# A change to a kernel

A Trainium2 kernel in Tile. Each change is traced through the code before it is run; then its result is given, and at the end why.

## The inputs

From the reference program:

~~~python
D_MODEL = 1024
BATCH = 1
SEQ = 256
DEPTH = 2
DEC_BATCH = 1
DEC_SEQ = 1024
PAST_LEN = 256
GRID_W = 64
N_EVEN = (DEPTH + 1) // 2
N_ODD = DEPTH // 2
EPS = 1e-6
ROPE_BASE = 10000.0
NEG_INF = -1e30
Q_BLOCK = 128
A_HEADS = 16
A_KV_HEADS = 4
A_HEAD_DIM = 64
A_WIDTH = A_HEADS * A_HEAD_DIM
A_KV_WIDTH = A_KV_HEADS * A_HEAD_DIM
WINDOW = 128
BLOCK = 128
B_HEADS = 4
B_HEAD_DIM = 256
B_WIDTH = B_HEADS * B_HEAD_DIM
B_CHUNK = 64
B_CONV = 3
C_HEADS = 16
C_NOPE = 64
C_ROPE = 32
C_VDIM = 64
C_Q_RANK = 384
C_KV_RANK = 256
C_WIDTH = C_HEADS * C_VDIM
AB_SIZES = [A_WIDTH, A_KV_WIDTH, A_KV_WIDTH, A_WIDTH, B_WIDTH, B_WIDTH, B_WIDTH, B_WIDTH, B_WIDTH, 4 * B_HEADS]
AB_IN = sum(AB_SIZES)
AB_SPLITS = [sum(AB_SIZES[:i + 1]) for i in range(len(AB_SIZES) - 1)]
C_SIZES = [C_Q_RANK, C_KV_RANK, C_ROPE, C_WIDTH]
C_IN = sum(C_SIZES)
C_SPLITS = [sum(C_SIZES[:i + 1]) for i in range(len(C_SIZES) - 1)]
kernel_name = "hybrid_dit_swa_mlstm_mla_step"
F32 = jnp.float32
~~~

The reference program's inputs, by name, type and shape:

~~~text
x_prompt: float32 [1, 256, 1024]
x_sample: float32 [1, 1024, 1024]
cache_a_k: float32 [1, 1, 256, 4, 64]
cache_a_v: float32 [1, 1, 256, 4, 64]
state_b_mem: float32 [1, 1, 2, 4, 256, 256]
state_b_norm: float32 [1, 1, 2, 4, 256]
state_b_max: float32 [1, 1, 2, 4]
cache_c_kv: float32 [1, 1, 256, 256]
cache_c_krope: float32 [1, 1, 256, 32]
c: float32 [1, 1024]
c_ctx: float32 [1024]
norm_g: float32 [2, 1024]
w_mod: float32 [2, 1024, 3072]
b_mod: float32 [2, 3072]
w_in_ab: float32 [1, 1024, 7696]
sink_a: float32 [1, 16]
conv_b: float32 [1, 3, 2048]
gate_bias_b: float32 [1, 16]
norm_b: float32 [1, 1024]
w_out_ab: float32 [1, 2048, 1024]
w_in_c: float32 [1, 1024, 1696]
q_norm_c: float32 [1, 384]
w_qb_c: float32 [1, 384, 1536]
kv_norm_c: float32 [1, 256]
w_kvb_c: float32 [1, 256, 2048]
w_out_c: float32 [1, 1024, 1024]
final_norm: float32 [1024]
~~~

## The kernel

This version passes the check below. Parts that the changes do not touch are left out, as marked.

~~~python
import itertools
from contextlib import ExitStack
from functools import partial
import numpy as np
import concourse.bass as bass
import concourse.tile as tile
from concourse import mybir
F32 = mybir.dt.float32
F32R = mybir.dt.float32r
BF16 = mybir.dt.bfloat16
AF = mybir.ActivationFunctionType
ALU = mybir.AluOpType
# ... lines 13 to 15 left out
D = 1024
TS = 1024
TP = 256
T = TS + TP
PAST = 256
NT = T // 128
KD = D // 128
# ... lines 23 to 66 left out
class Kern:
    def __init__(self, tc, I, O, dbg):
        self.tc, self.nc, self.I, self.O, self.dbg = tc, tc.nc, I, O, dbg
# ... lines 70 to 74 left out
    def later(self, f, n=1):
        if self.flow:
            self.flow.later(f, n)
        else:
            f()
    def sc(self, pool, shape, dt, tag, bufs=2):
        return self.t(pool, shape, dt, *(("scr", RING) if pool is self.ring else (tag, bufs)))
    def nm(self, s):
        self.uid += 1
        return f"{s}_{self.uid}"
    def mm(self, out, lhsT, rhs, start, stop):
        return self.nc.tensor.matmul(out, lhsT, rhs, start=start, stop=stop)
# ... lines 87 to 89 left out
    def t(self, pool, shape, dt, tag, bufs=None):
        return pool.tile(shape, dt, tag=tag, name=self.nm(tag), **({"bufs": bufs} if bufs else {}))
    def set_psum(self, **banks):
        for p in getattr(self, "psum", {}).values():
            p.release()
        self.psum = {k: self.tc.alloc_tile_pool(name=self.nm("ps" + k), bufs=n, space=PSUM, reuse_waits="tile")
# ... lines 96 to 100 left out
    def ps(self):
        return self.bank("mm" if "mm" in self.psum else "S")
# ... lines 103 to 108 left out
    def dma(self, out, in_):
        f = lambda a: a.bitcast(F32) if a.dtype == F32R else a
        self.nc.sync.dma_start(f(out), f(in_))
    def dma_act(self, out, in_):
        self.nc.scalar.dma_start(out, in_)
def body(tc, I, O, dbg=None, stop_at=None):
    K = Kern(tc, I, O, dbg)
    with ExitStack() as ctx:
        K.const = ctx.enter_context(tc.tile_pool(name="const", bufs=1))
        K.dram = ctx.enter_context(tc.tile_pool(name="dram", bufs=1, space=DRAM))
        K.left = lambda n: tc.alloc_tile_pool(name=n, bufs=1, side="left", reuse_waits="tile")
        K.right = lambda n: tc.alloc_tile_pool(name=n, bufs=1, side="right", reuse_waits="tile")
        K.set_psum(S=6, T=2)
# ... lines 122 to 125 left out
def pipelined(gens, ahead):
    waiting = []
    for g in gens:
        for use in g:
            waiting.append(use)
            if len(waiting) > ahead:
                waiting.pop(0)()
# ... lines 133 to 135 left out
class Flow:
    def __init__(self):
        self.now, self.due = 0, {}
    def later(self, f, n):
        self.due.setdefault(self.now + n, []).append(f)
# ... lines 141 to 151 left out
    K.small = small
    K.ident = small[:, 0, :]
    K.mbf = c.tile([128, 3, 128], BF16, tag="mbf", name="mbf")
# ... lines 155 to 159 left out
    K.vpad = unit[:, 1:5].rearrange("p (a e) -> p a e", a=2)
    K.sel = [unit[:, 1:3], unit[:, 0:2]]
    K.mhalf = c.tile([128, 1], F32, tag="mhalf", name="mhalf")
    nc.vector.memset(K.mhalf, -0.5)
def setup_cond(K, sp):
    nc, c = K.nc, K.const
    K.condT = c.tile([128, 16], F32, tag="condT", name="condT")
# ... lines 167 to 172 left out
    ps = K.ps()
# ... lines 174 to 177 left out
    K.gcol = c.tile([128, 16], F32, tag="gcol", name="gcol")
    ps = K.ps()
# ... lines 180 to 183 left out
    K.bcol = sp.tile([128, 16], F32, tag="bcol", name="bcol")
    ps = K.ps()
# ... lines 186 to 188 left out
    K.modd = [K.t(K.dram, [2, 3 * D], F32, f"modd{l}") for l in range(2)]
    K.A = [None, None]
    K.Bm = [None, None]
# ... lines 192 to 199 left out
def mod_start(K, pool, k, ws):
    nc, l, c = K.nc, 0, K.const
    if k == 0:
        K.A[l], K.Bm[l] = [c.tile([128, 2, 8], F32, tag=f"{n}{l}", name=f"{n}{l}") for n in "AB"]
    ps = K.ps()
    for i in range(2):
        for j in range(KD):
            K.mm(ps[0:2, i * 128:(i + 1) * 128], K.condT[:, j:16:8], ws[i][:, j, :], j == 0, j == KD - 1)
    rows = K.t(pool, [2, 256], F32, "mrow", 3)
    nc.scalar.mul(rows, ps[0:2, 0:256], 0.5)
    def columns():
# ... lines 211 to 213 left out
        nc.vector.tensor_scalar(K.Bm[l][:, :, k], pc[:, 0:2], K.bcol[:, k:k + 1], None, ALU.add)
        nc.vector.tensor_scalar(K.A[l][:, :, k], pc[:, 2:4], K.bcol[:, 8 + k:9 + k], K.gcol[:, k:k + 1],
                                ALU.add, ALU.mult)
    return columns
def mod_ab(K, l, mv):
# ... lines 219 to 221 left out
    for cd in range(2):
        nc.vector.tensor_copy(B[:, cd, :], mv[:, cd, 0, :])
        nc.vector.scalar_tensor_tensor(A[:, cd, :], mv[:, cd, 1, :], 1.0, K.gcol[:, l * 8:(l + 1) * 8],
                                       ALU.add, ALU.mult)
    K.A[l], K.Bm[l] = A, B
def mod_steps(K, p, blocks, ahead, width=512):
    nc = K.nc
    parts = [(l, f, k) for l, f in blocks for k in range(KD)]
    asked = []
    def ask():
        if parts:
            l, f, k = parts.pop(0)
            w = K.t(p, [128, width], F32, "mw", ahead)
            K.dma(w, K.I["w_mod"][l, k * 128:(k + 1) * 128, f:f + width])
            asked.append(w)
    def total(l, f, acc):
        ps = K.ps()
        for cd in range(2):
            K.mm(ps[0:2, 0:width], K.sel[cd], acc[:, cd], cd == 0, cd == 1)
        bm = K.t(p, [2, width], F32, "bmod", 1)
        K.dma(bm, K.I["b_mod"][l:l + 1, f:f + width].to_broadcast([2, width]))
        nc.vector.scalar_tensor_tensor(bm, ps[0:2, 0:width], 0.5, bm, ALU.mult, ALU.add)
        K.dma(K.modd[l][:, f:f + width], bm)
    for _ in range(ahead):
        ask()
    late = None
    for l, f in blocks:
        acc = K.t(p, [128, 2, width], F32, "macc", 2)
        for k in range(KD):
            w = asked.pop(0)
            for cd in range(2):
                c = K.condT[:, cd * KD + k:cd * KD + k + 1]
                if k == 0:
                    nc.vector.tensor_scalar(acc[:, cd], w, c, None, ALU.mult)
                else:
                    nc.vector.scalar_tensor_tensor(acc[:, cd], w, c, acc[:, cd], ALU.mult, ALU.add)
            ask()
            if late and k == 5:
                late()
                late = None
            yield
# ... lines 263 to 268 stand in the diff
        self.src, self.w, self.wf, self.when, self.asked = K.I[src][0], [], [], [], 0
    def ask(self):
        K, F, a = self.K, sum(n for _, n in self.cols), 2 * self.asked
        wf = K.t(self.wp, [128, 2, self.width], F32, "wf", 2)[:, :, 0:F]
        o = 0
        for c0, n in self.cols:
            K.dma(wf[:, :, o:o + n], self.src[a * 128:(a + 2) * 128, c0:c0 + n].rearrange("(k p) f -> p k f", p=128))
            o += n
        self.asked += 1
        self.wf.append(wf)
    def split(self):
        K, F, wf = self.K, sum(n for _, n in self.cols), self.wf.pop(0)
        for k in range(2):
# ... lines 282 to 284 left out
            self.w.append((wh, wl))
    def load(self):
        while len(self.w) < KD:
            if self.asked < KD // 2 and len(self.wf) < 2:
                self.ask()
            else:
                self.split()
    def run(self):
        units = self.fn(self.w)
        if self.K.pairs:
            for half in range(2):
                for u in units[0:2]:
                    u.products(half, 2)
                    yield u.cost / 2
            units = units[2:]
        for u in units:
            n = u.cost if self.K.pairs else 2 * u.cost
            for i in range(n):
                u.products(i, n)
                yield u.cost / n
class Unit:
    def __init__(self, K, w, fs, F, h, l, done, across):
        self.K, self.w, self.fs, self.F, self.h, self.l, self.done, self.across = K, w, fs, F, h, l, done, across
        self.n = F if across else h.shape[2]
        self.cost = 2 if self.n == 512 else 1
    def products(self, part, n):
        K = self.K
        if not part:
            self.ps = K.ps()
        for k in range(part * KD // n, (part + 1) * KD // n):
            a, b = [t[:, self.fs:self.fs + self.F] for t in self.w[k]]
            h, l = self.h[:, k, :], self.l[:, k, :]
            for i, (x, y) in enumerate(((h, a), (h, b), (l, a)) if self.across else ((a, h), (a, l), (b, h))):
                K.mm(self.ps[0:128, 0:self.n], x, y, k + i == 0, k == KD - 1 and i == 2)
        if part == n - 1:
            self.done(self.ps)
            K.filled = K.flow and K.flow.now
def unit_T(K, w, fs, ci, done):
    return Unit(K, w, fs, 128, K.hTh[ci], K.hTl[ci], done, False)
def unit_N(K, w, F, tt, done):
    ci, i = chunk_of(tt)
    s = slice(i * 128, (i + 1) * 128)
    return Unit(K, w, 0, F, K.hTh[ci][:, :, s], K.hTl[ci][:, :, s], done, True)
def weave(main, n, side, total, lag=0):
    spent = 0
    for i in range(n):
        next(main, None)
        while spent * n < (i + 1 - lag) * total:
            spent += next(side, total)
    for _ in side:
        pass
class Dense:
    def __init__(self, blocks):
        self.blocks, self.mods, self.t = blocks, iter(()), -3
    def run(self, *args):
        for _ in self.stream(*args):
            pass
    def stream(self, n, step=0):
        for _ in range(n):
            b = self.blocks.pop(0)
            b.load()
            if self.blocks:
                self.blocks[0].load()
            for cost in b.run():
                self.t += cost if step else 0
                while step and self.t >= step:
                    next(self.mods, None)
                    self.t -= step
                yield cost
    def units(self, n):
        for _ in range(n):
# ... lines 356 to 368 left out
def mod_cols(K, l, sp):
    nc = K.nc
    rows = K.t(sp, [32, 128], F32, "modrow", 1)
    for a in range(2):
        K.dma(rows[a * 16:(a + 1) * 16, :], K.modd[l][a, 0:2 * D].rearrange("(k p) -> k p", p=128))
    ps = K.psT()
    K.tr(ps[:, 0:32], rows)
    mc = K.t(sp, [128, 32], F32, "modc", 1)
    nc.vector.tensor_copy(mc, ps[:, 0:32])
    mod_ab(K, l, mc.rearrange("p (c a k) -> p c a k", c=2, a=2))
def gate_rows(K, p, l):
    return [gate_row(K, p, l, cd, f"gate{cd}") for cd in range(2)]
def gate_row(K, p, l, cd, tag="gate"):
# ... lines 382 to 391 left out
def hT_chunk(K, l, ci, xs_tiles, tmp_pool):
    nc = K.nc
    tok0, N = CHUNKS[ci]
    cd = 0 if ci < 2 else 1
    A, B = K.A[l], K.Bm[l]
    for k in range(KD):
        ps = K.psT()
# ... lines 399 to 408 left out
        ps = K.psT()
# ... lines 410 to 416 left out
def xT_mod(K, l, ci, k, t):
    nc = K.nc
    cd = 0 if ci < 2 else 1
# ... lines 420 to 423 left out
def norm_x(K, pool, x, bufs=5):
# ... lines 425 to 439 left out
def rope(K, pool, ps, P, tok0, N, tab, rot, eng=None):
# ... lines 441 to 448 left out
def split_out(K, pool, src, P, N, scale, dh, dl, eng=None):
# ... lines 450 to 461 left out
def rope_split(K, pool, ps, t0, N, scale, dh, dl):
# ... lines 463 to 467 left out
    def first():
        nc.vector.tensor_mul(t, ps[:, 0:N], tab[:, 0, t0:t0 + N])
        K.later(add)
    def add():
        nc.vector.tensor_add(t, t, s)
        split = partial(split_to, K, pool, t, 128, N, scale, dh, dl)
        K.later(split) if K.spread else split()
    K.later(first) if K.spread else first()
def split_to(K, pool, src, P, N, scale, dh, dl, l=None):
# ... lines 477 to 489 left out
    K.later(store)
# ... lines 491 to 497 left out
def silu2_out(K, pool, ps, N, dst, tag="sz_th"):
# ... lines 499 to 501 left out
    nc.vector.scalar_tensor_tensor(th, th, 1.0, ps[:, 0:N], ALU.add, ALU.mult)
    K.later(lambda: K.dma(dst, th if len(dst.shape) == 2 else th.rearrange("p (c t) -> p c t", t=128)))
def layer_ab(K):
    nc, I = K.nc, K.I
    left, right = K.left, K.right
# ... lines 507 to 512 left out
    d["aT"] = [dram([KD, 128, 128], F32, f"aT{t}") for t in range(NT)]
    d["bT"] = [dram([KD, 128, 128], F32, f"bT{t}") for t in range(NT)]
    d["in"] = [dram([NT, 128, 1028], F32, f"in{h}") for h in range(4)]
    d["st"] = [dram([NT, 128, 1024], F32, f"st{h}") for h in range(4)]
    d["sd"] = [dram([NT, 128, 256], F32R, f"sd{h}") for h in range(4)]
    d["g"] = dram([4, NT, 2, 3, 128], F32, "grow")
    K.hTh, K.hTl = [], []
    hp = right("hT0")
    for ci, (t0, N) in enumerate(CHUNKS):
        K.hTh.append(hp.tile([128, KD, N], F32R, tag=f"hh{ci}", name=f"hTh{ci}"))
        K.hTl.append(hp.tile([128, KD, N], F32R, tag=f"hl{ci}", name=f"hTl{ci}"))
    wp = K.wp = right("w0")
    sp = left("start")
    setup_cond(K, sp)
    def load_x(tt):
        x = K.t(sp, [128, D], F32, "xin", 6)
        K.dma(x, x_src(K, tt))
        ss = K.t(sp, [128, 1], F32, "xss", 4)
        jk = K.t(sp, [128, D], BF16, "xjk", 1)
        nc.scalar.activation(jk, x, AF.Square, accum_out=ss)
        r = rstd_of(K, sp, ss, D, EPS, "xr")
# ... lines 534 to 540 stand in the diff
    done, ready, late = [], [], []
    def start_x(tt):
        x = load_x(tt)
        ci, i = chunk_of(tt)
        def rest():
            xT_tile(K, x, xT[ci][:, :, i * 128:(i + 1) * 128])
            if i == CHUNKS[ci][1] // 128 - 1:
                ready.append(ci)
                for j in done:
                    xT_mod(K, 0, ci, j, xT[ci][:, j, :])
        return rest
    def start_mod(k):
        ws = mod_load(K, sp, k)
        fin = mod_start(K, sp, k, ws)
        def rest():
            fin()
            done.append(k)
# ... lines 558 to 560 left out
    xs, ks = iter(range(NT)), iter(range(KD))
    for n, a in enumerate("mxmxmxmxmxmxmxmxxx"):
        late.append(start_x(next(xs)) if a == "x" else start_mod(next(ks)))
        if n == 12:
            blocks[0].load()
        if len(late) > 2:
            late.pop(0)()
    for f in late:
        f()
    sp.release()
    gp = left("gates")
    tp = right("scr")
    K.ring = tp
    K.cvp = right("conv")
    for h in range(4):
        blocks += b_proj(K, wp, tp, h)
# ... lines 577 to 593 stand in the diff
    w = I["w_out_ab"][0]
    opened = []
    def release():
        for pool in (K.rpool, tp, wp, hp):
            pool.release()
        K.ring = None
        p = right("wo1")
        opened.append(p)
        wt = load_wout(K, p, w, [8, 9, 10, 11, 12, 13, 14, 15, 0, 1])
        gate = gate_rows(K, p, 0)
        steps = out_steps(K, p, Attention.ORDER, wt, lambda tt: gate[0 if tt < 8 else 1], lambda tt: x_src(K, tt),
                          lambda tt: ((d["bT"][tt], 0, 5), (d["bT"][tt], 5, 8, d["aT"][tt], 0, 2)), lambda tt: K.y1[tt])
        next(steps)
        return steps
    K.set_psum(S=3, mm=3, T=2)
    bp = left("mls")
# ... lines 610 to 616 stand in the diff
        K.set_psum(D=2, mm=3, V=1)
        ap = left("att")
        a_sinks(K, ap)
        steps = beside_attention(K, ap, dense, release)
    K.flow = None
# ... lines 622 to 627 stand in the diff
    opened.pop().release()
    hp = K.hp1 = right("hT1")
    K.hTh, K.hTl = [], []
    for ci, (t0, N) in enumerate(CHUNKS):
        K.hTh.append(hp.tile([128, KD, N], F32R, tag=f"hh{ci}", name=f"h1Th{ci}"))
        K.hTl.append(hp.tile([128, KD, N], F32R, tag=f"hl{ci}", name=f"h1Tl{ci}"))
    wp = K.w1 = right("w1")
    sp = right("cst")
    K.cblocks = c_blocks(K)
    K.cblocks[0].load()
    xst = []
    for tt in range(NT):
# ... lines 640 to 643 left out
        xst.append(norm_x(K, sp, y, 4))
# ... lines 645 to 648 left out
    sp.release()
    p.release()
def load_wout(K, p, src, ks):
    nc = K.nc
    K.wbufs = 2 * len(ks) + (1 if len(ks) == 6 else 2)
# ... lines 654 to 658 left out
    def begin(i, wf):
        out.append([K.t(p, [128, D], F32R, "w", K.wbufs) for _ in range(2)])
        if K.flow:
            split(i, wf, 0)
            K.later(partial(split, i, wf, 1))
        else:
            split(i, wf)
    for i, k in enumerate(ks):
        wf = K.t(p, [128, D], F32, "w", K.wbufs)
        def ask(i=i, k=k, wf=wf):
            K.dma(wf, src[k * 128:(k + 1) * 128, :])
            K.later(partial(begin, i, wf), 4)
        K.later(ask, 1 + 3 * i)
    return out
def out_tile(K, p, srcs, wt, gate, res, nk, each=None, xb=1, fast=False):
    nc = K.nc
    x = K.t(p, [128, D], F32, "o_x", xb)
    K.dma(x, res)
    y = K.t(p, [128, D], F32, "w", K.wbufs)
    parts = []
# ... lines 679 to 694 left out
        ps = K.ps()
# ... lines 696 to 704 left out
def a_values(K, gt, wt):
    nc, I, d, tp = K.nc, K.I, K.d, K.tp
    def done(tt, ps):
# ... lines 708 to 719 left out
def a_keys(K, wt):
    nc, I, d, tp = K.nc, K.I, K.d, K.tp
# ... lines 722 to 731 left out
    def out(pt, j):
        ko = K.sc(tp, [128, 512], F32, "rp_s")[:, 0:256].rearrange("p (a f) -> p a f", a=2)
        nc.vector.tensor_copy(ko, pt[:, 0:256].rearrange("p (a f) -> p a f", a=2))
        K.later(lambda: K.dma(
            K.O["new_cache_a_k"][0, 0, :, 2 * j:2 * j + 2, :].rearrange("(a p) g d -> p a (g d)", p=128), ko))
# ... lines 737 to 747 left out
    def done(j, ci, ps):
# ... lines 749 to 758 left out
    K.sink = ap.tile([128, 16], F32, tag="sink", name="sink")
# ... lines 760 to 763 left out
        split_to(K, K.tp, ps, 128, N, None, dh, dl, l=K.sc(K.tp, [128, 512], F32R, "so_l"))
# ... lines 765 to 775 left out
class Attention:
    ORDER = (0, 1, 2, 8, 3, 4, 5, 9, 6, 7)
    LEAD = 12
    def __init__(self, K, ap):
        self.K, self.ap = K, ap
# ... lines 781 to 784 left out
        self.use, self.score, self.ask = {}, {}, {}
# ... lines 786 to 797 left out
        at = lambda tick, f: self.ask.setdefault(tick, []).append(f)
# ... lines 799 to 812 left out
        for t, nm in zip(self.kk, ("kh", "kl")):
# ... lines 814 to 818 left out
    def run(self, pump, extra):
        K, flow = self.K, self.K.flow
        for i in range(self.end + 5):
            flow.now += 1
            pump(flow.now)
            for f in self.ask.get(i, ()):
                f()
            if i - 2 in self.score:
                G, h = self.score[i - 2]
                if h % 2:
                    G.normal(h // 2)
            if i - 1 in self.score:
                G, h = self.score[i - 1]
                G.peak(h)
            if i in self.use:
                G, k = self.use[i]
                G.turn(k)
                G.split(k)
            if i - 1 in self.use:
                G, k = self.use[i - 1]
                if k:
                    G.weighted(k)
                if k == len(G.kbs) - 1:
                    G.out()
            if i - 1 in self.score:
                G, h = self.score[i - 1]
                G.exp(h)
            flow.step()
            extra(i)
            if i - 1 in self.use:
                G, k = self.use[i - 1]
                if not k:
                    G.weighted(k)
            if i in self.score:
                G, h = self.score[i]
                G.scores(h)
class Group:
# ... lines 856 to 867 left out
        self.P, self.D = {}, {}
    def load(self):
        K, d, g, b = self.A.K, self.A.K.d, self.g, self.b
        self.q = K.t(self.A.ap, [128, 4, 128], F32R, "att_q", 2)
        for half, nm in enumerate(("qh", "ql")):
            K.dma(self.q[half * 64:half * 64 + 64], d[nm][g][:, b * 128:(b + 1) * 128].rearrange("(h d) t -> d h t", d=64))
    def load_gate(self):
        K, d, g, b = self.A.K, self.A.K.d, self.g, self.b
# ... lines 876 to 878 left out
        K, (kh, kl), b, off, c0 = self.A.K, self.A.kk, self.b, self.off, self.c0
# ... lines 880 to 890 left out
    def peak(self, h):
        K, ap, S = self.A.K, self.A.ap, self.D[h]
        if h % 2 == 0:
            P = K.t(ap, [128, 2, 648], F32, "att_p", 5) if self.b < 8 else K.t(ap, [128, 2, 264], F32, "att_pp", 2)
# ... lines 895 to 899 left out
    def exp(self, h):
        P, nm, den = self.P[h // 2]
# ... lines 902 to 904 left out
    def normal(self, pr):
        P, _, den = self.P[pr]
        nc = self.A.K.nc
        nc.vector.reciprocal(den, den)
        for i in range(2):
            pv = P[:, i, 0:self.w]
            nc.gpsimd.tensor_scalar(pv, pv, den[:, i:i + 1], 1.0, ALU.mult, ALU.mult)
    def turn(self, k):
        K, o = self.A.K, k * 128
# ... lines 914 to 917 left out
        K, ap = self.A.K, self.A.ap
# ... lines 919 to 923 left out
        K, kb = self.A.K, self.kbs[k]
# ... lines 925 to 929 left out
    def out(self):
        K, nc, sz = self.A.K, self.A.K.nc, self.sz
        v = self.av.rearrange("p (j r t) -> p j r t", j=2, r=2)
        o = K.t(self.A.ap, [128, 2, 128], F32, "att_o", 2)
        nc.scalar.mul(o[0:64], v[64:128, :, 0, :], 0.5)
        nc.scalar.mul(o[64:128], v[0:64, :, 1, :], 0.5)
        nc.vector.scalar_tensor_tensor(o[0:64], v[0:64, :, 0, :], 0.5, o[0:64], ALU.mult, ALU.add)
        nc.vector.scalar_tensor_tensor(o[64:128], v[64:128, :, 1, :], 0.5, o[64:128], ALU.mult, ALU.add)
        def gated():
            nc.gpsimd.tensor_mul(o, o, sz)
            K.later(lambda: K.dma(K.d["aT"][self.b][2 * self.g:2 * self.g + 2].rearrange("j p t -> p j t"), o))
        K.later(gated)
def beside_attention(K, ap, dense, release):
    A = Attention(K, ap)
    units, spent, steps, left = dense.units(1), 0, None, 160
    lead = A.LEAD + 1
    n = lead + 4
    def extra(i):
# ... lines 948 to 950 left out
        if i == n:
            steps = release()
# ... lines 953 to 958 left out
def out_steps(K, p, tts, wt, gate, res, srcs, dst, nk=5):
    nc, tts = K.nc, list(tts)
    T = [dict(tt=tt, a={}, s={}) for tt in tts]
# ... lines 962 to 999 left out
        ps = [None, None]
# ... lines 1001 to 1014 left out
def gates(K, pp, gp, gt):
    nc, I = K.nc, K.I
    cw = gp.tile([48, 128], F32, tag="cwr", name="cwr")
    K.dma(cw, I["conv_b"][0].rearrange("j (k p) -> (j k) p", p=128))
    K.cw = pp.tile([128, 3, 16], F32, tag="cw", name="cw")
    ps = K.psT()
    K.tr(ps[:, 0:48], cw)
    pv = ps[:, 0:48].rearrange("p (j k) -> p j k", j=3)
# ... lines 1023 to 1026 left out
    K.nb = pp.tile([128, 8], F32, tag="nb", name="nb")
    ps = K.psT()
# ... lines 1029 to 1032 left out
    K.n0 = pp.tile([128, 2, 4, 2, 2], F32, tag="n0", name="n0")
    K.n1 = pp.tile([128, 2, 4, 2], F32, tag="n1", name="n1")
    nc.vector.memset(K.n0, 0.0)
    ps = K.psT()
# ... lines 1037 to 1086 left out
    B = gp.tile([36, T], F32, tag="gB", name="gB")
    M = gp.tile([36, T], F32, tag="gM", name="gM")
# ... lines 1089 to 1091 left out
    nc.vector.tensor_tensor_scan(B[f, :], rst[f, :], LF[f, :], 0.0, ALU.mult, ALU.add)
    nc.vector.tensor_tensor_scan(B[b, ::-1], rst[b, ::-1], LF[b, ::-1], 0.0, ALU.mult, ALU.add)
    for lo, hi, ini in ((0, TS, True), (TS, T, False)):
        for rows, rev in ((f, False), (b, True)):
# ... lines 1096 to 1098 left out
            nc.vector.tensor_tensor_scan(v[0], v[1], v[2], m0[rows, :] if ini else 0.0, ALU.add, ALU.max)
# ... lines 1100 to 1102 left out
    mp = gp.tile([36, NT], F32, tag="mp", name="mp")
    mn = gp.tile([36, NT], F32, tag="mn", name="mn")
    bl = gp.tile([36, NT], F32, tag="bl", name="bl")
    for X in (mp, mn, bl):
# ... lines 1107 to 1113 left out
    nc.vector.tensor_copy(mp[f, 1:8], mn[f, 0:7])
    nc.vector.tensor_copy(mp[f, 0:1], m0[f, :])
    nc.vector.tensor_copy(mp[f, 9:10], mn[f, 8:9])
    nc.vector.tensor_copy(mp[b, 0:7], mn[b, 1:8])
    nc.vector.tensor_copy(mp[b, 7:8], m0[b, :])
    nc.vector.tensor_copy(mp[b, 8:9], mn[b, 9:10])
# ... lines 1120 to 1123 left out
    bc = lambda X: X.unsqueeze(2).to_broadcast([36, NT, 128])
    r3 = lambda X: X.rearrange("p (c t) -> p c t", t=128)
    nc.vector.tensor_add(r3(wi), r3(u), bc(mp))
    nc.scalar.activation(wi, wi, AF.Exp)
    dl = gp.tile([36, NT], F32, tag="dl", name="dl")
# ... lines 1129 to 1131 left out
    nc.vector.tensor_add(dl, dl, mp)
# ... lines 1133 to 1135 left out
    d["w0"] = K.t(K.dram, [36, NT], F32, "w0row")
    r4 = lambda X, dr: X[32 * dr:32 * dr + 4, :].rearrange("h (c t) -> h c t", t=128)
    for dr in range(2):
        K.dma(d["g"][:, :, dr, 0, :], r4(u, 1 - dr))
        K.dma(d["g"][:, :, dr, 1, :], r4(u, dr))
        K.dma(d["g"][:, :, dr, 2, :], r4(wi, dr))
    K.dma(d["w0"], dl)
    K.w0 = pp.tile([128, 2, 4, NT], F32, tag="w0b", name="w0b")
    for a in range(2):
        K.dma(K.w0[:, a], d["w0"][32 * a:32 * a + 4, :].rearrange("h c -> (h c)").unsqueeze(0)
                          .to_broadcast([128, 4 * NT]).rearrange("p (h c) -> p h c", h=4))
# ... lines 1147 to 1157 stand in the diff
    def qk_block(qk, wt):
        pre = [[], []]
        return [unit_T(K, wt, j * 128, ci, lambda ps, ci=ci, j=j: K.later(partial(taken, pre[j], ps, ci, qk, j)))
                for j in range(2) for ci in range(3)]
    def taken(pre, ps, ci, qk, j):
        N = CHUNKS[ci][1]
        p = K.sc(tp, [128, 516], F32, "cpre")
        pre.append(p)
# ... lines 1166 to 1168 left out
        else:
            nc.vector.tensor_copy(pre[0][:, 513:514], ps[:, 0:1])
            nc.vector.tensor_copy(p[:, 0:1], pre[0][:, 512:513])
            K.later(partial(conv, pre[0], 0, qk, j))
        if ci:
            nc.vector.memset(p[:, N + 1:N + 2], 0.0)
            K.later(partial(conv, p, ci, qk, j), 3 - ci)
    def conv(p, ci, qk, j):
# ... lines 1177 to 1180 left out
        def taps():
            nc.vector.scalar_tensor_tensor(x, p[:, 0:N], cw[:, 0:1], x, ALU.mult, ALU.add)
            nc.vector.scalar_tensor_tensor(x, p[:, 2:N + 2], cw[:, 2:3], x, ALU.mult, ALU.add)
            th = K.sc(tp, [128, 512], F32, "cth")[:, 0:N]
            nc.scalar.activation(th, x, AF.Tanh, scale=1.0 if qk == 0 else 16.0)
            K.later(lambda: silu(th))
        def silu(th):
            nc.vector.scalar_tensor_tensor(x, th, 1.0, x, ALU.add, ALU.mult)
            o = (256 if qk == 0 else 0) + j * 128
            K.later(lambda: K.dma(d["in"][h][t0 // 128:(t0 + N) // 128, :, o:o + 128].rearrange("c p t -> p c t"),
                                  x.rearrange("p (c t) -> p c t", t=128)))
        K.later(taps)
    def by_token(f):
        return lambda wt: [unit_N(K, wt, 256, tt, lambda ps, tt=tt: K.later(partial(f, ps, tt))) for tt in range(NT)]
    def v_split(ps, tt):
# ... lines 1196 to 1199 left out
        K.later(lambda: K.dma(d["in"][h][tt][:, 512:1028].rearrange("p (a e) -> p a e", a=2), v))
    def o_tanh(ps, tt):
        v = K.sc(tp, [128, 256], F32, "obt")
        nc.scalar.activation(v, ps[:, 0:256], AF.Tanh, scale=0.5)
        K.later(lambda: K.dma(d["st"][h][tt][:, 512:768], v))
    def z_block(wt):
        if h == 3:
            K.cvp.release()
# ... lines 1208 to 1210 left out
        def done(ci, j, ps):
            t0, N = CHUNKS[ci]
            o = 768 + j * 128
            K.later(partial(silu2_out, K, tp, ps, N,
                            d["st"][h][t0 // 128:(t0 + N) // 128, :, o:o + 128].rearrange("c p t -> p c t")))
        return [unit_T(K, wt, j * 128, ci, partial(done, ci, j)) for ci in range(3) for j in range(2)]
    return [DenseBlock(K, wp, [(o + h * 256, 256)], f, 6, 272) for o, f in
            ((O_QB, partial(qk_block, 0)), (O_KB, partial(qk_block, 1)), (O_VB, by_token(v_split)), (O_OB, by_token(o_tanh)), (O_ZB, z_block))]
class Visit:
    STEPS = ((-7, "load"), (-6, "load_keys"), (-5, "load_scores"), (-5, "load_state"), (-4, "load_other"),
             (-2, "load_gate"), (1, "load_silu"),
             (-2, "keep_keys"), (-1, "keep_scores"), (2, "keep_out"), (2, "keep_state"), (7, "store"),
             (-4, "masked"), (-2, "weighted"), (5, "turned"), (-4, "scores"), (0, "products"),
             (1, "update"), (6, "gated"), (-3, "decay"), (-2, "decay_split"), (-2, "state_split"), (-1, "split"),
             (1, "normal"), (2, "mixed"), (3, "rms"), (4, "scaled"))
# ... lines 1226 to 1232 stand in the diff
        self.keyed = self.renew if not other else not (sample and first)
    def load(self):
        K, d, h, c, dr = self.K, self.K.d, self.h, self.c, self.dr
        bc = lambda x, n: x.unsqueeze(0).to_broadcast([128, n, 128])
        if self.other or not self.turn:
            self.X = K.t(self.bp, [128, 1028], F32R, "in", 4)
# ... lines 1239 to 1242 left out
        if self.other:
            self.um = K.t(self.bp, [128, 2, 128], F32, "um", 3)
            K.dma(self.um, bc(d["g"][h, c, dr, 0:2], 2))
        if not self.zero:
            self.wi = K.t(self.bp, [128, 1, 128], F32, "wi", 3)
            K.dma(self.wi, bc(d["g"][h, c, dr, 2:3], 1))
    def part(self, o):
        return self.K.d["st"][self.h][self.c][:, o:o + 256]
    def load_keys(self):
        if not self.other and not self.turn and self.renew:
            self.km = self.K.t(self.bp, [128, 256], F32, "km", 3)
            self.K.dma(self.km, self.part(0))
    def load_scores(self):
        if not self.other and not self.turn:
            self.sd = self.K.t(self.bp, [128, 2, 128], F32R, "sdr", 3)
            self.K.dma(self.sd, self.K.d["sd"][self.h][self.c].rearrange("p (a f) -> p a f", a=2))
    def load_state(self):
        K, I, h, dr = self.K, self.K.I, self.h, self.dr
        if self.first and self.sample:
            C = self.st[self.key] = K.t(self.bp, [128, 2, 258], F32, "Cs", 2)
            K.dma(C[:, :, 0:256], I["state_b_mem"][0, 0, dr, h].rearrange("(j p) e -> p j e", p=128))
            K.nc.vector.tensor_copy(C[:, :, 256:258], K.n0[:, dr, h])
    def load_other(self):
        if not self.other and not self.turn:
            self.ho = self.K.t(self.bp, [128, 256], F32, "ho", 3)
            self.K.dma(self.ho, self.part(256))
    def load_gate(self):
        if not self.other:
            self.tho = self.K.t(self.bp, [128, 256], F32, "tho", 3)
            self.K.dma(self.tho, self.part(512))
    def load_silu(self):
        if not self.other:
            self.sz = self.K.t(self.bp, [128, 256], F32, "sz", 3)
            self.K.dma(self.sz, self.part(768))
    def masked(self):
        K, nc = self.K, self.K.nc
        if not self.other and self.turn:
            self.X = self.kept[self.c].X
        if self.other:
            nc.gpsimd.tensor_add(self.um, self.um, K.small[:, 2 - self.dr:4 - self.dr, :])
    def weighted(self):
        K, nc = self.K, self.K.nc
        if not self.zero:
            self.qw = K.t(self.bp, [128, 2, 128], F32, "qw", 1)
            nc.gpsimd.tensor_mul(self.qw, self.parts()[1], self.wi.to_broadcast([128, 2, 128]))
    def parts(self):
        return [self.X[:, o:o + 256].bitcast(F32).rearrange("p (j t) -> p j t", j=2) for o in (0, 256)]
    def scores(self):
        if self.other:
            K, (kT, qT) = self.K, self.parts()
            self.S = K.psT()
            for j in range(2):
                K.tr(self.S[:, j * 128:(j + 1) * 128], kT[:, j, :])
            for j in range(2):
                K.mm(self.S[:, 256:384], kT[:, j, :], qT[:, j, :], j == 0, j == 1)
    def decay(self):
        if not self.other:
# ... lines 1300 to 1306 stand in the diff
        nc.vector.tensor_mul(um, self.S[:, 256:384].unsqueeze(1).to_broadcast([128, 2, 128]), um)
    def decay_split(self):
        if self.other:
            nc, um = self.K.nc, self.um
            self.both = self.K.t(self.bp, [128, 2, 2, 128], F32R, "sd", 2)
            nc.scalar.copy(self.both[:, :, 0, :], um)
            nc.vector.tensor_sub(self.both[:, :, 1, :], um, self.both[:, :, 0, :].bitcast(F32))
            self.sd = self.both[:, 1]
    def state_split(self):
        if not self.zero:
            K, C = self.K, self.st[self.key]
            self.Ch, self.Cl = [K.t(self.bp, [128, 2, 258], F32R, n, 2) for n in ("Ch", "Cl")]
            K.nc.scalar.copy(self.Ch, C)
            K.nc.vector.tensor_sub(self.Cl, C, self.Ch.bitcast(F32))
    def split(self):
        K, nc = self.K, self.K.nc
# ... lines 1323 to 1325 left out
        if self.renew:
            ws = K.cols[1][:, self.c, self.col:self.col + 1]
            self.kh, self.kl = [K.t(self.bp, [128, 256], F32R, n, 1) for n in ("kwh", "kwl")]
            nc.scalar.mul(self.kh, self.km, ws)
            nc.vector.scalar_tensor_tensor(self.kl, self.km, ws, self.kh.bitcast(F32), ALU.mult, ALU.subtract)
        if not self.zero:
            self.qh, self.ql = [K.t(self.bp, [128, 2, 128], F32R, n, 1) for n in ("qh", "ql")]
            nc.scalar.copy(self.qh, self.qw)
            nc.vector.tensor_sub(self.ql, self.qw, self.qh.bitcast(F32))
    def products(self):
        K = self.K
# ... lines 1337 to 1340 left out
        K.mm(out, sh, vh, True, False)
        K.mm(out, sh, vl, False, False)
        K.mm(out, sl, vh, False, self.zero)
        if not self.zero:
            for j in range(2):
                K.mm(out, self.qh[:, j, :], self.Ch[:, j, :], False, False)
                K.mm(out, self.qh[:, j, :], self.Cl[:, j, :], False, False)
                K.mm(out, self.ql[:, j, :], self.Ch[:, j, :], False, j == 1)
        if self.renew:
            self.dC = [K.psS()[:, 0:258] for _ in range(2)]
            for j, o in enumerate(self.dC):
                s = slice(j * 128, (j + 1) * 128)
                K.mm(o, self.kh[:, s], vh, True, False)
                K.mm(o, self.kh[:, s], vl, False, False)
                K.mm(o, self.kl[:, s], vh, False, True)
    def update(self):
        K, nc, c = self.K, self.K.nc, self.c
        if self.renew:
            if self.zero:
                self.st[self.key] = K.t(self.bp, [128, 2, 258], F32, "Cp", 2)
            C = self.st[self.key]
            for j, o in enumerate(self.dC):
                if self.zero:
                    nc.vector.tensor_copy(C[:, j, :], o)
                else:
                    nc.vector.scalar_tensor_tensor(C[:, j, :], C[:, j, :], K.w0[:, self.dr, self.h, c:c + 1], o,
                                                   ALU.mult, ALU.add)
    def normal(self):
        K, nc, out = self.K, self.K.nc, self.H
        r = K.t(self.bp, [128, 1], F32, "hr", 4)
        nc.vector.tensor_scalar(r, out[:, 256:257], -1.0, K.cols[2][:, self.c, self.col:self.col + 1], ALU.mult, ALU.max)
        nc.vector.tensor_max(r, out[:, 256:257], r)
        nc.vector.reciprocal(r, r)
        if self.other:
            self.ho = K.t(self.bp, [128, 256], F32, "ho", 3)
# ... lines 1376 to 1379 left out
        self.hh = K.t(self.bp, [128, 256], F32, "hh", 4)
        nc.vector.scalar_tensor_tensor(self.hh, out[:, 0:256], r[:, 0:1], self.ho, ALU.mult, ALU.add)
    def mixed(self):
        if not self.other:
            K, nc = self.K, self.K.nc
            nc.vector.scalar_tensor_tensor(self.hh, self.tho, 1.0, self.hh, ALU.add, ALU.mult)
            self.ss = K.t(self.bp, [128, 1], F32, "hss", 4)
            nc.scalar.activation(self.tho, self.hh, AF.Square, accum_out=self.ss)
    def rms(self):
        if not self.other:
            self.rs = rstd_of(self.K, self.bp, self.ss, 256, 4 * EPS, "hrs")
# ... lines 1391 to 1414 left out
    def keep_state(self):
        if self.final:
            K, C, dr, h = self.K, self.st[self.key], self.dr, self.h
            K.dma(K.O["new_state_b_mem"][0, 0, dr, h].rearrange("(j p) e -> p j e", p=128), C[:, :, 0:256])
            K.nc.vector.tensor_copy(K.n1[:, dr, h], C[:, :, 256])
# ... lines 1420 to 1423 left out
def visits(K, bp, h):
    st, kept = {}, {}
    v = lambda *a: Visit(K, bp, h, st, kept, *a)
    out = []
    for i in range(4):
        out += [v(i, 0, True, i == 0, False, True, i == 3), v(7 - i, 1, True, i == 0, False, True, i == 3)]
        if i == 1:
            out += [v(8, 0, False, True, False, True), v(9, 1, False, True, False, True)]
    for i in range(4, 8):
        out += [v(i, 0, True, False, i == 7, False, i == 4), v(7 - i, 1, True, False, i == 7, False, i == 4)]
# ... lines 1434 to 1440 stand in the diff
    lead = -min(o for o, _ in Visit.STEPS)
    slots = lead + 2 * len(vs) + max(o for o, _ in Visit.STEPS)
    for s in range(slots):
        flow.now = s
        for o, name in Visit.STEPS:
            i, odd = divmod(s - lead - o, 2)
            if not odd and 0 <= i < len(vs):
                getattr(vs[i], name)()
        flow.step()
# ... lines 1450 to 1455 stand in the diff
    n = K.t(bp, [16, 128], F32, "hh", 4)
    K.nc.vector.tensor_copy(n, pt[0:16, 0:128])
    K.dma(K.O["new_state_b_norm"][0, 0].rearrange("d h (j p) -> (d h j) p", p=128), n)
QSC = float((64 + 32) ** -0.5)
def c_blocks(K):
    d = K.dc = {}
# ... lines 1462 to 1465 left out
    d["aT"] = [dram([KD, 128, 256], F32, f"caT{c}") for c in range(5)]
    def z_block(z, wt):
        def done(ci, j, ps):
            t0, N = CHUNKS[ci]
            silu2_out(K, K.szp, ps, N, d["sz"][2 * z + j][:, t0:t0 + N])
        return [unit_T(K, wt, j * 128, ci, partial(done, ci, j)) for ci in range(3) for j in range(2)]
    def u_block(b, wt):
        def done(tt, ps):
# ... lines 1474 to 1478 left out
        return [unit_N(K, wt, 336, tt, partial(done, tt)) for tt in range(NT)]
# ... lines 1480 to 1483 left out
def u_norm(K, tt):
# ... lines 1485 to 1490 left out
    nc.vector.tensor_scalar(r[:, 0:1], ss[:, 0:1], 1.0 / 384, EPS, ALU.mult, ALU.add)
    nc.vector.tensor_scalar(r[:, 1:2], ss[:, 1:2], 1.0 / 256, EPS, ALU.mult, ALU.add)
    nc.gpsimd.tensor_tensor(r, r, K.mhalf.to_broadcast([128, 2]), ALU.pow)
# ... lines 1494 to 1509 left out
def split_sb(K, src, h, l, scale=None):
# ... lines 1511 to 1517 left out
def layer_c(K):
    nc, I, d = K.nc, K.I, K.dc
    left, right = K.left, K.right
    cu = K.cu = left("cu")
    K.szp = right("szp")
# ... lines 1523 to 1525 left out
    K.kvb = cu.tile([128, 256], F32, tag="kvb", name="kvb")
    K.dma(K.kvb, I["kv_norm_c"].to_broadcast([128, 256]))
    K.rtab = cu.tile([128, 2, TS], F32, tag="rtabc", name="rtabc")
    K.cc = cu.tile([128, 2, 288], F32, tag="cc", name="cc")
    K.u = [cu.tile([128, 672], F32, tag=f"u{t}", name=f"u{t}") for t in range(NT)]
    dense = Dense(K.cblocks)
# ... lines 1532 to 1536 left out
    ps = K.psT()
# ... lines 1538 to 1544 left out
    dense.mods = mod_steps(K, cu, [(1, 2 * D + f) for f in range(0, D, 256)], 4, 256)
    dense.run(3, 0.8)
    for _ in dense.mods:
# ... lines 1548 to 1557 left out
    C = Mla(K, wp, cq, ckv)
# ... lines 1559 to 1602 left out
    K.set_psum(S=3, T=3, V=1, mm=1)
# ... lines 1604 to 1613 left out
    def out(tt):
        p = fin["p"]
        if tt in (0, 8):
            fin["gate"] = gate_row(K, p, 1, tt // 8)
        src = d["aT"][tt // 2][:, :, (tt % 2) * 128:(tt % 2) * 128 + 128]
        dst = K.O["y_sample"][0, tt * 128:(tt + 1) * 128] if tt < 8 else K.O["y_prompt"][0, (tt - 8) * 128:(tt - 7) * 128]
        ss = K.t(p, [128, 4], F32, "fss", 3)
        def square(sl, y, x):
            nc.scalar.activation(x[:, sl], y[:, sl], AF.Square, accum_out=ss[:, sl.start // 512:sl.start // 512 + 1])
        y = out_tile(K, p, [(src, 0, 4), (src, 4, 8)], fin["w"], fin["gate"], K.y2[tt], 4, square, fast=tt == NT - 1)
        nc.vector.tensor_add(ss[:, 2:3], ss[:, 0:1], ss[:, 1:2])
        r = rstd_of(K, p, ss[:, 2:3], D, EPS, "fr")
        for n in range(0, D, 512):
            sl = slice(n, n + 512)
            nc.vector.scalar_tensor_tensor(y[:, sl], y[:, sl], r[:, 0:1], fin["fn"][:, sl], ALU.mult, ALU.mult)
            K.dma(dst[:, sl], y[:, sl])
# ... lines 1630 to 1632 left out
    K.ps = K.psS
# ... lines 1634 to 1637 left out
class Mla:
    SLOTS = ((3, 4, 5), (0, 1, 2), (3, 5, 0), (4, 6, 1), (0, 2, 4), (3, 5, 1), (4, 6, 3), (0, 2, 1))
    def __init__(self, K, wp, cq, ckv):
        self.K, self.wp, self.cq, self.ckv = K, wp, cq, ckv
# ... lines 1642 to 1645 left out
        K, kr, n = self.K, self.K.dc["kr"], len(self.KV)
# ... lines 1647 to 1655 left out
        tiles = []
# ... lines 1657 to 1661 left out
        K = self.K
        for c, (_, N) in enumerate(CHUNKS):
# ... lines 1664 to 1669 left out
        K, wp, nc = self.K, self.wp, self.K.nc
# ... lines 1671 to 1682 left out
        K, wp, nc = self.K, self.wp, self.K.nc
# ... lines 1684 to 1701 left out
        ps = self.K.ps()
        self.products(ps, self.w[p][1], [t[c] for t in self.ckv], 2)
        self.spread(ps, self.KV[p % 2], slice(c * 512, (c + 1) * 512))
    def values(self, q, c, i):
        K = self.K
        ps = K.ps()
# ... lines 1708 to 1715 left out
        K, (t0, N) = self.K, CHUNKS[ci]
        ps = K.ps()
# ... lines 1718 to 1735 left out
        for _ in self.scores(p):
# ... lines 1737 to 1751 left out
    def scores(self, p):
        K, nc, ap, keys = self.K, self.K.nc, self.ap, self.KV[p % 2]
        for t0, par in ((t0, par) for t0 in range(0, T, 256) for par in range(2)):
            sample = t0 < TS
# ... lines 1756 to 1758 left out
            P = {}
# ... lines 1760 to 1769 left out
            def finish(b):
                st = K.t(ap, [128, 8], F32, "cst", 4)
                nm, wt, dw, rd = st[:, 0:1], st[:, 1:4], st[:, 4:7], st[:, 7:8]
                if sample:
# ... lines 1774 to 1778 left out
                    for c in range(3):
                        pv = P[b, c]
# ... lines 1781 to 1820 left out
        K, nc = self.K, self.K.nc
# ... lines 1822 to 1871 left out
def kernel(**inputs):
# ... lines 1873 to 1875 left out
    arrays, I, O = {}, {}, {}
    feeds = {n: np.ascontiguousarray(inputs[n]) for n in _INS}
    feeds.update(_constants())
    for n, a in feeds.items():
        arrays[f"in_{n}"] = a
        I[n] = nc.dram_tensor(f"in_{n}", a.shape, mybir.dt.from_np(a.dtype), kind="ExternalInput").ap()
# ... lines 1882 to 1887 left out
~~~

## The check

Each version is built for the chip and then run in the instruction-level simulator with its race detector on. The run must end, and the outputs must be finite and agree with the reference within bounds. A version can fail by a data race, a semaphore race, a deadlock, NaN or inf, wrong values, a read of memory that it has not written, or a refusal by the build. The simulator fills memory that was never written with NaN and refuses most reads of bytes that still belong to an earlier tile. Tile gives a tile its slot at its first write; tiles of one tag take their slots in the order in which the code first writes them, while other ready work may be reordered; a deadlock over slots is found when the kernel is built.

## Change 1, to the kernel above

~~~diff
--- before.py
+++ after.py
@@ -263,6 +263,44 @@
         late = partial(total, l, f, acc)
     if late:
         late()
+def mod_slots(K, p, blocks):
+    nc = K.nc
+    parts = [(l, f, k) for l, f in blocks for k in range(0, KD, 2)]
+    asked = []
+    def ask():
+        if parts:
+            l, f, k = parts.pop(0)
+            w = K.t(p, [128, 2, 128], F32, "mw", 2)
+            K.dma(w, K.I["w_mod"][l, k * 128:(k + 2) * 128, f:f + 128].rearrange("(k p) f -> p k f", p=128))
+            asked.append(w)
+    def total(l, f, acc, bm):
+        ps = K.ps()
+        for cd in range(2):
+            K.mm(ps[0:2, 0:128], K.sel[cd], acc[:, cd], cd == 0, cd == 1)
+        K.later(partial(out, l, f, bm, ps))
+    def out(l, f, bm, ps):
+        nc.vector.scalar_tensor_tensor(bm, ps[0:2, 0:128], 0.5, bm, ALU.mult, ALU.add)
+        K.later(lambda: K.dma(K.modd[l][:, f:f + 128], bm))
+    for _ in range(2):
+        ask()
+    for l, f in blocks:
+        acc = K.t(p, [128, 2, 128], F32, "macc", 1)
+        bm = K.t(p, [2, 128], F32, "bmod", 1)
+        K.dma(bm, K.I["b_mod"][l:l + 1, f:f + 128].to_broadcast([2, 128]))
+        for k in range(KD):
+            w = asked[0][:, k % 2, :]
+            for cd in range(2):
+                c = K.condT[:, cd * KD + k:cd * KD + k + 1]
+                if k == 0:
+                    nc.vector.tensor_scalar(acc[:, cd], w, c, None, ALU.mult)
+                else:
+                    nc.vector.scalar_tensor_tensor(acc[:, cd], w, c, acc[:, cd], ALU.mult, ALU.add)
+            if k % 2:
+                asked.pop(0)
+                K.later(ask)
+                if k == KD - 1:
+                    K.later(partial(total, l, f, acc, bm))
+                yield
 class DenseBlock:
     def __init__(self, K, wp, cols, fn, bufs, width, src="w_in_ab"):
         self.K, self.wp, self.cols, self.fn, self.bufs, self.width = K, wp, cols, fn, bufs, width
@@ -534,7 +572,7 @@
         nc.vector.tensor_scalar(x, x, r[:, 0:1], None, ALU.mult)
         return x
     gt = K.const.tile([128, NT, 16], F32, tag="gt", name="gt")
-    mods = [(0, 2 * D + f) for f in range(0, D, 512)] + [(1, f) for f in range(0, 2 * D, 512)]
+    mods = [(0, 2 * D + f) for f in range(0, D, 128)] + [(1, f) for f in range(0, 2 * D, 128)]
     blocks = [DenseBlock(K, wp, [(O_VA, 256), (O_G, 16)], partial(a_values, K, gt), 6, 272)]
     dense = Dense(blocks)
     xT = [sp.tile([128, KD, N], F32, tag=f"xT{ci}", name=f"xT{ci}") for ci, (_, N) in enumerate(CHUNKS)]
@@ -577,17 +615,11 @@
     blocks.append(DenseBlock(K, wp, [(O_KA, 256)], partial(a_keys, K), 6, 272))
     for g in range(4):
         blocks += a_proj(K, wp, g)
-    mp = left("mod")
-    dense.mods = mod_steps(K, mp, mods, 4)
     K.tp = gtp = left("gtmp")
-    dense.run(1, 1)
-    weave(gates(K, gp, gtp, gt), 5, dense.stream(1, 1), 10)
-    dense.run(3, 1)
-    for _ in dense.mods:
-        pass
-    mod_cols(K, 1, mp)
+    dense.run(1)
+    weave(gates(K, gp, gtp, gt), 5, dense.stream(1), 10)
+    dense.run(3)
     gtp.release()
-    mp.release()
     K.tp = tp
     K.y1 = [K.t(K.dram, [128, D], F32, f"y1_{t}") for t in range(NT)]
     K.y2 = [K.t(K.dram, [128, D], F32, f"y2_{t}") for t in range(NT)]
@@ -610,7 +642,7 @@
     K.flow = Flow()
     with K.tc.manual_schedule():
         K.pairs = True
-        beside_memory(K, bp, dense, 24, 240)
+        beside_memory(K, bp, dense, 24, 240, mods)
         K.pairs, K.spread = False, True
         bp.release()
         gp.release()
@@ -622,6 +654,7 @@
     ap.release()
     K.set_psum(S=5, T=3)
     p = left("wo2")
+    mod_cols(K, 1, p)
     wt = load_wout(K, p, w, range(2, 8))
     for _ in steps:
         pass
@@ -1147,11 +1180,13 @@
     yield
     K.cols = []
     for nm, src in (("cv", v), ("cws", ws), ("cem", M)):
-        col = pp.tile([128, NT, 36], F32, tag=nm, name=nm)
+        col = pp.tile([128, NT, 8], F32, tag=nm, name=nm)
         ps = K.psT()
         for c in range(NT):
             K.tr(ps[:, c * 36:(c + 1) * 36], src[:, c * 128:(c + 1) * 128])
-        nc.vector.tensor_copy(col, ps[:, 0:NT * 36].rearrange("p (c q) -> p c q", q=36))
+        pv = ps[:, 0:NT * 36].rearrange("p (c q) -> p c q", q=36)
+        for a in range(2):
+            nc.vector.tensor_copy(col[:, :, 4 * a:4 * a + 4], pv[:, :, 32 * a:32 * a + 4])
         K.cols.append(col)
 def b_proj(K, wp, tp, h):
     nc, d = K.nc, K.d
@@ -1226,7 +1261,7 @@
     def __init__(self, K, bp, h, st, kept, c, dr, sample, first, last, other, turn=False):
         self.K, self.bp, self.h, self.st, self.kept = K, bp, h, st, kept
         self.c, self.dr, self.sample, self.first, self.other, self.turn = c, dr, sample, first, other, turn
-        self.key, self.col = (dr, sample), 32 * dr + h
+        self.key, self.col = (dr, sample), 4 * dr + h
         self.zero = first and not sample
         self.renew = not (sample and last)
         self.final = last and not sample
@@ -1300,7 +1335,7 @@
             return
         K, nc, c, um = self.K, self.K.nc, self.c, self.um
         for i in range(2):
-            q = 32 * (self.dr if i else 1 - self.dr) + self.h
+            q = 4 * (self.dr if i else 1 - self.dr) + self.h
             nc.scalar.activation(um[:, i, :], um[:, i, :], AF.Exp, bias=K.cols[0][:, c, q:q + 1])
         self.km = K.t(self.bp, [128, 256], F32, "km", 3)
         nc.scalar.copy(self.km, self.S[:, 0:256])
@@ -1434,7 +1469,8 @@
         if i == 4:
             out += [v(9, 0, False, False, True, False), v(8, 1, False, False, True, False)]
     return out
-def beside_memory(K, bp, dense, n, total):
+def beside_memory(K, bp, dense, n, total, mods):
+    steps, done = mod_slots(K, bp, mods), 0
     vs = [v for h in range(4) for v in visits(K, bp, h)]
     flow = K.flow
     units, spent = dense.units(n), 0
@@ -1450,6 +1486,11 @@
         while spent * slots < (s + 1) * total:
             spent += next(units, total)
         dense.pump(s)
+        while done * (slots - 8) < (s + 1) * 4 * len(mods):
+            next(steps, None)
+            done += 1
+    for _ in steps:
+        pass
     flow.drain()
     pt = K.psT()
     K.tr(pt[0:16, 0:128], K.n1.rearrange("p d h j -> p (d h j)"))
~~~

### Trace

1. The hunks, in order.
- `mod_slots` is new. It uses pool `bp` with tags "mw" (2 slots, [128,2,128]), "macc" (1 slot, [128,2,128]) and "bmod" (1 slot, [2,128]), a bank from `K.ps()`, DMAs on the sync queue, and `K.modd` in DRAM.
- `mods` goes from pieces of 512 columns to pieces of 128.
- The pool "mod", `mod_steps` and `mod_cols` leave the start phase, and `dense.run` loses its step.
- `beside_memory` receives `mods`.
- `mod_cols(K, 1, p)` moves into pool "wo2".
- `K.cols` tiles shrink from 36 to 8 columns, with two copies each.
- `self.col` and `q` use a stride of 4 in place of 32.
- `beside_memory` builds the generator and advances it after `dense.pump(s)`.

2. Column renumbering. The transposes still write `ps[:, c * 36:(c + 1) * 36]`, 360 fp32 of a 512-wide bank. For a=0 the copy moves columns 0..3 to 0..3; for a=1 it moves 32..35 to 4..7. The old index 32*dr+h becomes 4*dr+h, so dr=1, h=3 moves from 35 to 7. The printed readers are `decay` through `q`, and `split` and `normal` through `self.col`; both definitions changed. Each VectorE copy has one PSUM input, which is legal. This closes for the printed readers.

3. Counts. `range(0, D, 128)` gives 8 pieces and `range(0, 2 * D, 128)` gives 16, so `len(mods)` is 24. The generator yields at k = 1, 3, 5, 7, four times a piece, 96 in all. `visits` makes 8+2+8+2 = 20 per head, 80 in total. STEPS runs from -7 to 7, so `slots` = 7+160+7 = 174. The pacing test is `done * 166 < (s + 1) * 96`, at most one advance per slot. All 96 advances are asked for by s+1 = 166, and later calls meet `next(steps, None)`. The bound closes.

4. Can `asked[0]` be empty? Two asks come first. An advance pops one entry and schedules `K.later(ask)` for the next slot. That `flow.step()` precedes the next advance, so the list is back at two. The third "mw" tile is written after the popped tile's last VectorE read has been issued, so two slots suffice. This closes.

5. Pacing by hand. done=0 advances at s=0. done=1 needs 166 < 96(s+1), so s=1. done=2 needs 332, so s=3. done=3 needs 498, so s=5. done=4 needs 664 < 672, so s=6. The first piece therefore takes slots 0, 1, 3, 5, and the second starts in slot 6. A middle trip has the same gaps of one or two slots, since 166/96 is about 1.73.

6. "macc" with one slot. At s=5, `K.later(partial(total, l, f, acc, bm))` is due in slot 6. `flow.step()` in slot 6 issues the two matmuls reading `acc`; afterwards the generator opens the second piece and its `tensor_scalar` writes the new `acc`. The old tile's last read precedes the new first write in the code. One slot is enough.

7. "bmod" with one slot: does the same hold? The old `bm` lives further. `total` in slot 6 does `K.later(partial(out, l, f, bm, ps))`, due in slot 7. `out` writes `bm` on VectorE and schedules `K.later(lambda: K.dma(K.modd[l][:, f:f + 128], bm))`, due in slot 8. But in slot 6 the second piece has already executed `bm = K.t(p, [2, 128], F32, "bmod", 1)` and `K.dma(bm, K.I["b_mod"]...)`. Order in the code: load of bm#2 (slot 6), VectorE update of bm#1 (slot 7), store of bm#1 (slot 8).

8. What this means for the slot. The first write of bm#2 is the sync-queue load, and it needs the only "bmod" slot. That slot is free only after bm#1's last access, the store. The store is issued by the same `K.dma`, `self.nc.sync.dma_start`, two slots behind the load. The loop runs within `with K.tc.manual_schedule():`. If that keeps each queue in the code's order, the load waits for the store's completion while the store stands behind the load on the same queue. That is a cycle.

9. Might a longer gap save it? The next piece starts one or two slots after the last advance of the previous one, while the store comes three slots after. With a gap of two, `out` precedes the load but the store still follows it. No piece boundary escapes, and the first is met in slot 6.

10. Might reordering save it? A scheduler free to hold back the load and let the store pass would break the cycle. The other tags suggest that this section is not so free: "hh" has 4 slots for a life from `normal` (1) to `store` (7) with a visit every 2 slots, exactly 3+1; "qw" has 1 for a life from -2 to -1. These counts equal the lifetimes in program order. The definition of `manual_schedule` is not in the code, so this remains the point of doubt.

11. The bank from `total`. `set_psum(S=3, mm=3, T=2)` has "mm", so `K.ps()` takes one of three banks, held from slot s to `out` in s+1. With `K.pairs`, two dense units can be open too. The `bank`, `units` and `pump` lines that would settle the count are left out. The group starts and stops inside `total`, in a tile with its own bank, which is enough for what the Trainium skill's PSUM page asks of groups with `first_mm`.

12. Operands of the new work. `K.sel[cd]` is [128,2] and `acc[:, cd]` [128,128], both SBUF; `out` reads one PSUM input. The `w_mod` load takes partitions from dim 0 of the tile, 2 rows of 128 columns. `bm` is two partitions from a broadcast source. All are legal.

13. Consumers. `gate_rows(K, p, 0)` runs in `release`, after `beside_memory`, so its DRAM rows have been written in the code. `mod_cols(K, 1, p)` follows too, with T=3 banks; `K.flow = None` stands before it. Its `K.A[1]` is set before the second-layer `hT` work. Data order closes.

14. Space. `bp` gains 2*1024+1024+512 = 3584 bytes a partition; the three column tiles lose 3*10*28*4 = 3360 bytes. "wo2" gains 512+128 bytes, apart from what `mod_ab` allocates in left-out lines. The total cannot be formed, and the growth is small.

15. Weighing. The column change, the pacing, "mw" and "macc" hold. The "bmod" tag has one slot but two overlapping lives at every piece boundary, with the new load ahead of the old store on one queue. The build's slot check should find this cycle first, at the second piece. The forecast is a deadlock; the doubt is whether the manual section may move the store ahead.

Verdict before the run: it deadlocks (chance of passing: 14 in 100).

### Result

The version deadlocked.

~~~text
DeadlockException: Deadlock detected!
Tile bmod_487_2806 (needed by I-2807, InstDMACopy from kernel.py::111) is waiting for a slot of tag 'bmod' of pool 'mls' (bufs=1); all of that tag's slots are held by bmod_437_2548.
If the tiles on a line above must be live at the same time, raise bufs= for their tag or give some of them another tag.
  line 1925, in kernel: with tile.TileContext(nc, schedule_with_timeline_sim=True) as tc:
~~~

## Trying a fix

Steps 7 and 8 found it: the message's `bmod_487_2806`, needed by I-2807, is the second piece's load in slot 6, while `bmod_437_2548` holds the one "bmod" slot until its store in slot 8. A repair must put each load behind the previous store; doing so needs no extra SBUF.

~~~diff
--- before.py
+++ after.py
@@ -286,7 +286,8 @@
     for l, f in blocks:
         acc = K.t(p, [128, 2, 128], F32, "macc", 1)
-        bm = K.t(p, [2, 128], F32, "bmod", 1)
-        K.dma(bm, K.I["b_mod"][l:l + 1, f:f + 128].to_broadcast([2, 128]))
         for k in range(KD):
+            if k == 4:
+                bm = K.t(p, [2, 128], F32, "bmod", 1)
+                K.dma(bm, K.I["b_mod"][l:l + 1, f:f + 128].to_broadcast([2, 128]))
             w = asked[0][:, k % 2, :]
             for cd in range(2):
~~~

If a piece's last advance is in slot s, its store is issued in s+3. The next piece reaches k = 4 on its third advance, in s+4 at the earliest, so the load follows the store. `out` still comes after that load, and space is unchanged. The extra "mm" bank of `total` likely fits among three, but rests on left-out lines; the moved `mod_cols` and the space total may hide another fault. Chance of passing: 74 in 100.

The patched version passed the check.

The run confirms the moved load and, for the check, the three "mm" banks and the space, which the try guessed at from left-out lines; the patched version was not run on a chip. The patch cures the fault for the check and gives up part of the load's lead over `out`. "s+4 at the earliest" should be s+5. "A repair must" is too strong: two slots also separate these lives. The message names no piece; the second is likely.

## Why change 1 failed

A tile of a full tag gets its slot only after the holder's last access, and within the manual schedule the order in the code is kept. The rule comes from the slot message together with the run, since the body of `manual_schedule` is left out. Before the change, `total` in `mod_steps` wrote the bias load, the update and the store one after another, so one "bmod" slot held one life at a time.

On a chip. The build stops while the instructions are being ordered, so no program exists and nothing reaches a chip.

The trace in hindsight. Steps 7 and 8 decided it, with the slots of step 5; they recount correctly. Step 10 is false in "a life from `normal` (1) to `store` (7) with a visit every 2 slots, exactly 3+1": in STEPS "store" precedes "normal", so with that life three `hh` tiles are live in code order, not four. Steps 7 to 10 leaned on unprinted lines, the `step` of `Flow` and the body of `manual_schedule`. The failing run settles that doubt: the store was not moved ahead of the load. The patched version also settles, for the check, the bank count of step 11 and the space of step 14.

To carry over. When a generator's work is deferred with `K.later` and its tiles have one slot, compare the slot of the last deferred access with the slot of the next piece's first write, and either put that write, a prefetching load included, after it in the code or give the tag as many slots as there are lives open at once.
